# A change to a kernel

A Trainium2 kernel in raw Bass. Each change is traced through the code before it is run; then its result is given, and at the end why.

## The inputs

From the reference program:

~~~python
D_MODEL = 2048
BATCH = 1
SEQ = 256
DEPTH = 1
DIFF_HEADS = 8
DIFF_D = 64
NSA_HEADS = 8
NSA_KV = 2
NSA_GROUP = NSA_HEADS // NSA_KV
NSA_DK = 128
NSA_DV = 128
CMP_LEN = 32
CMP_STRIDE = 16
CMP_HIDDEN = 256
SLC_LEN = 64
SLC_TOPK = 16
WINDOW = 512
N_BUCKETS = 32
MAX_DISTANCE = 128
D_FF = 5632
CONV_W = 3
Q_BLOCK = 128
EPS = 1e-6
NEG = -1e30
FORCE = 1e30
TINY = 1e-30
DIFF_QK = DIFF_HEADS * 2 * DIFF_D
DIFF_V = DIFF_HEADS * 2 * DIFF_D
NSA_Q = NSA_HEADS * NSA_DK
NSA_K = NSA_KV * NSA_DK
NSA_V = NSA_KV * NSA_DV
N_GATES = NSA_HEADS * 3
SPLIT_SIZES = (DIFF_QK, DIFF_QK, DIFF_V, NSA_Q, NSA_K, NSA_V, NSA_K, NSA_V, NSA_K, NSA_V, N_GATES)
IN_COLS = 2 * DIFF_QK + DIFF_V + NSA_Q + 3 * (NSA_K + NSA_V) + N_GATES
MIX_WIDTH = DIFF_HEADS * 2 * DIFF_D + NSA_HEADS * NSA_DV
N_MIXERS = 2
N_A_LAYERS = (DEPTH + N_MIXERS - 1) // N_MIXERS
N_B_LAYERS = DEPTH // N_MIXERS
HGRN_EXPAND = 128
HGRN_HEADS = D_MODEL // HGRN_EXPAND
HGRN_KEY_DIM = HGRN_HEADS * HGRN_EXPAND
def setup_inputs(seed=0):
    out = dict(first_inputs(seed))
    for name, value in second_inputs(seed + 1).items():
        if name != "x":
            out[name + "_2"] = value
    return out
def setup_inputs(seed=0):
    import zlib
    import numpy as np
    out = dict(_drawn_inputs(seed))
    spreads = {}
    factors = {'lambda_q2': 51.384,
     'cmp_pos_k': 8.0,
     'conv_b': 5.499,
     'hgrn_gnorm_2': 16.437,
     'norm_pre_mix_2': 3.585,
     'norm_post_mix_2': 4.931,
     'norm_pre_ffn_2': 4.331,
     'norm_post_ffn_2': 23.139}
    for name, (base, spread) in spreads.items():
        noise = np.random.default_rng([zlib.crc32(name.encode()), seed]).standard_normal(out[name].shape)
        drawn = base * np.exp(spread * noise) if base else spread * noise
        out[name] = __import__('jax').numpy.asarray(drawn.astype(out[name].dtype))
    for name, factor in factors.items():
        out[name] = (out[name] * factor).astype(out[name].dtype)
    return out
~~~

## The kernel

This version passes the check below. Parts that the changes do not touch are left out, as marked.

~~~python
import math
from contextlib import ExitStack
import concourse.bass as bass
from concourse import mybir
ALU = mybir.AluOpType
ACT = mybir.ActivationFunctionType
F32 = mybir.dt.float32
F32R = mybir.dt.float32r
U8 = mybir.dt.uint8
AX = mybir.AxisListType
P = 128
S = 256
NT = S // P
D = 2048
KT = D // P
GC = 512
CK = 2
RING = 4
CPG = KT // CK
# ... lines 20 to 25 left out
NEG = -1e30
TINY = 1e-30
DIFF_H, NSA_H, NSA_KV = 8, 8, 2
NSA_GROUP = NSA_H // NSA_KV
DV, KC, VC, KS, VS, KW, VW = 2048, 4096, 4352, 4608, 4864, 5120, 5376
G0 = 5632
NGATE = 24
IN1 = G0 // GC
CMP_L, CMP_STRIDE, HID = 32, 16, 256
NC_ = (S - CMP_L) // CMP_STRIDE + 1
NCG = NSA_KV * NC_
CMP_LPC = CK * GC // HID
CMP_CH = CMP_L // CMP_LPC
# ... lines 39 to 49 left out
T_KC, T_VC, T_DQ, T_DK, T_NQ, T_KS, T_KW = 0, 2, 4, 12, 20, 28, 30
def bass_two_blocks(nc, T):
    with ExitStack() as ctx:
        def sb(name, shape, dt=F32, where=ctx):
            return where.enter_context(nc.sbuf_tensor(name, shape, dt))
        made = {}
        def sem(name):
            if name not in made:
                made[name] = ctx.enter_context(nc.semaphore(name))
            return made[name]
        raw = sb("raw", [P, RING, CK * GC])
        whi = sb("whi", [P, RING, CK * GC], F32R)
        wlo = sb("wlo", [P, RING, CK * GC], F32R)
        x = sb("x", [P, NT, D])
        ident = sb("ident", [P, P])
# ... lines 65 to 70 left out
        with ExitStack() as r:
            ybuf = sb("ybuf", [P, NT, D], where=r)
            hhi = sb("hhi", [P, FT, S], F32R, r)
            hlo = sb("hlo", [P, FT, S], F32R, r)
        with ExitStack() as r:
            utok = [sb(f"utok{j}", [P, NT, GC], where=r) for j in range(2)]
            cvg = sb("cvg", [P, 4, S], where=r)
            cvu = sb("cvu", [P, 4, S], where=r)
        with ExitStack() as r:
            sqj = sb("sqj", [P, D], where=r)
        with ExitStack() as r:
            ptok = sb("ptok", [P, NT, G0], where=r)
# ... lines 83 to 90 stand in the diff
            hidT = sb("hidT", [P, 2, 2, NCG], where=r)
            kcmpT = sb("kcmpT", [P, NCG], where=r)
            vcmp = sb("vcmp", [NC_, NSA_KV, P], where=r)
            cmask = sb("cmask", [P, 2, NT, NC_], where=r)
            sub = sb("sub", [P, P], where=r)
            lam4 = sb("lam4", [P, 4, 64], where=r)
            lamv = sb("lamv", [P, 8], where=r)
            pc = sb("pc", [P, NT, NSA_H, NC_], where=r)
            pcs = sb("pcs", [P, 4, NT, NSA_H], where=r)
# ... lines 100 to 128 left out
            at = sb("at", [P, HPG, NT, S], where=r)
# ... lines 130 to 137 left out
        sb("hold2", [P, NT * D + 2 * FT * S + 512])
        with ExitStack() as r:
            ahi = sb("ahi", [P, KT, S], F32R, r)
            alo = sb("alo", [P, KT, S], F32R, r)
        with ExitStack() as r:
            blk = sb("blk", [P, 2, CMP_L, NCG], where=r)
        with ExitStack() as r:
# ... lines 145 to 152 stand in the diff
        tp = [ctx.enter_context(nc.psum_tensor(f"tp{i}", [P, 4, S], F32)) for i in range(2)]
        landed = [sem(f"landed{i}") for i in range(RING)]
        hi_done, lo_done, chunk_used = sem("hi_done"), sem("lo_done"), sem("chunk_used")
        group_free = sem("group_free")
        cb, gb = {}, {}
        n = g = 0
        for name, chunks, groups in (("in1", IN1 * CPG, IN1), ("cmp", 2 * CMP_CH, 0), ("out1", NG * CPG, NG),
                                     ("up1", 2 * FG * CPG, 2 * FG), ("down1", NG * DCH, NG),
# ... lines 161 to 166 left out
        def load(sp, n, s, src, kk=CK):
            dst = raw[:, s, :].rearrange("p (k c) -> p k c", k=kk)
            if not (isinstance(n, int) and n < RING):
                sp.wait_ge(lo_done, n - RING + 1)
            sp.dma_start(dst, src).then_inc(landed[s], 16)
        def split_hi(act, n, s, turn):
            act.wait_ge(landed[s], turn)
            if not (isinstance(n, int) and n < RING):
                act.wait_ge(chunk_used, n - RING + 1)
            act.activation(whi[:, s, :], raw[:, s, :], ACT.Copy).then_inc(hi_done, 1)
        def split_lo(dve, n, s):
            dve.wait_ge(hi_done, n + 1)
            dve.tensor_tensor(wlo[:, s, :], raw[:, s, :], whi[:, s, :].bitcast(F32),
                              ALU.subtract).then_inc(lo_done, 1)
        def products(pe, n, s, out, xhi, xlo, k0, nk, ready=None):
            pe.wait_ge(lo_done, n + 1)
            for k in range(CK):
                kt = k0 + k
                if ready:
                    pe.wait_ge(sem("pre_lo"), lo_ready(ready, kt))
                c = slice(k * GC, (k + 1) * GC)
                for t in range(NT):
                    xh, xl = xhi[:, kt, t * P:(t + 1) * P], xlo[:, kt, t * P:(t + 1) * P]
                    pe.matmul(out[:, t, :], xh, whi[:, s, c], start=(kt == 0), stop=False)
                    pe.matmul(out[:, t, :], xh, wlo[:, s, c], start=False, stop=False)
                    mm = pe.matmul(out[:, t, :], xl, whi[:, s, c], start=False, stop=(kt == nk - 1))
            mm.then_inc(chunk_used, 1)
        def group(pe, g):
            if not (isinstance(g, int) and g < 2):
                pe.wait_ge(group_free, g - 1)
        def s_hi(act, ph, i, per, c):
            n = cb[ph] + c + i * per
            split_hi(act, n, c % RING, 16 * (cb[ph] // RING + c // RING + 1) + i * (16 * (per // RING)))
        def s_lo(dve, ph, i, per, c):
            split_lo(dve, cb[ph] + c + i * per, c % RING)
        def s_load(sp, ph, i, per, c, src, kk=CK):
# ... lines 203 to 208 left out
        def pre_pe(pe, ph, src, ready):
            for q in range(4):
# ... lines 211 to 213 left out
                for k in range(4):
                    for t in range(NT):
                        c = (4 * q + k) * P
                        mm = pe.transpose(tp[q % 2][:, k, t * P:(t + 1) * P], src[:, t, c:c + P], ident[:, :])
                mm.then_inc(sem("pre_turned"), 1)
        def pre_act(act, ph, gain):
            for q in range(4):
                act.wait_ge(sem("pre_turned"), 4 * PRE.index(ph) + q + 1)
                for k in range(4):
                    kt = 4 * q + k
# ... lines 224 to 226 left out
        def pre_dve(dve, ph, gain):
            for kt in range(KT):
                dve.wait_ge(sem("pre_hi"), lo_ready(ph, kt | 1))
                turned, hi = tp[kt // 4 % 2][:, kt % 4, :], ahi[:, kt, :].bitcast(F32)
# ... lines 231 to 245 left out
        def sumsq_dve(dve, ph, k):
# ... lines 247 to 250 left out
            dve.reciprocal(rstd[:, k, :], rstd[:, k, :]).then_inc(sem(f"{ph}_rstd"), 1)
# ... lines 252 to 265 left out
        def back_group_dve(dve, ph, i, gg, nch, gain_row):
            dve.wait_ge(sem(f"{ph}_gain"), 16)
            dve.wait_ge(chunk_used, cb[ph] + (gg + 1) * nch + i * (2 * nch))
            a = acc[(gb[ph] + gg) % 2]
            col = i * (2 * GC) + gg * GC
            for t in range(NT):
                dve.tensor_tensor(ybuf[:, t, bass.ds(col, GC)], a[:, t, :], gain_row[:, bass.ds(col, GC)],
                                  ALU.mult).then_inc(sem(f"{ph}_y"), 1)
# ... lines 274 to 314 left out
        BODY = 2 * CPG
# ... lines 316 to 321 left out
        def up_pe(pe, ph):
            def turn(i, half):
                pe.wait_ge(group_free, gb[ph] + half + 1 + i * 2)
                for k in range(4):
                    for t in range(NT):
                        mm = pe.transpose(tp[half][:, k, t * P:(t + 1) * P], utok[half][:, t, k * P:(k + 1) * P],
# ... lines 328 to 343 left out
        def up_act(act, ph, b, x_sem, x_count):
# ... lines 345 to 351 left out
            def centre(i, half):
                act.wait_ge(sem(f"{ph}_uturned{half}"), i + 1)
                act.wait_ge(sem(f"{ph}_hid"), i + 1)
                for k in range(4):
                    ct = i * 4 + (half * FT + k)
                    act.activation(cv[half][:, k, :], tp[half][:, k, :], ACT.Identity,
                                   bias=taps[:, b, 3, bass.ds(ct, 1)],
                                   scale=taps[:, b, 2 - b, bass.ds(ct, 1)]).then_inc(sem(f"{ph}_centre{half}"), 1)
# ... lines 360 to 386 left out
        def up_dve(dve, ph, b):
            cv = (cvg, cvu)
            def convolve(i, half):
                dve.wait_ge(sem(f"{ph}_centre{half}"), i * 4 + 4)
                for j, (tap, d) in enumerate((((1, 1), (0, 2)), ((0, 1), (2, -1)))[b]):
                    if j:
                        dve.wait_ge(sem(f"{ph}_conv{half}"), i * 8 + 4)
                    o = slice(d, S) if d > 0 else slice(0, S + d)
                    u = slice(0, S - d) if d > 0 else slice(-d, S)
                    for k in range(4):
                        ct = i * 4 + (half * FT + k)
                        dve.scalar_tensor_tensor(out=cv[half][:, k, o], in0=tp[half][:, k, u],
                                                 scalar=taps[:, b, tap, bass.ds(ct, 1)], in1=cv[half][:, k, o],
                                                 op0=ALU.mult, op1=ALU.add).then_inc(sem(f"{ph}_conv{half}"), 1)
# ... lines 401 to 413 left out
        def up_pool(pool, ph):
            pool.memset(prime[:, :], 0.0).then_inc(sem(f"{ph}_hid"), 1)
            with pool.Fori(0, FG) as i:
                pool.wait_ge(sem(f"{ph}_nl"), i + 1)
                pool.wait_ge(sem(f"{ph}_conv1"), i * 8 + 8)
                pool.tensor_tensor(cvg[:, :, :], cvg[:, :, :], cvu[:, :, :], ALU.mult).then_inc(sem(f"{ph}_pr"), 1)
# ... lines 420 to 425 left out
        def bcast(ap, at, n):
            a = [list(d) for d in ap.ap]
            return bass.AP(tensor=ap.tensor, offset=ap.offset, ap=a[:at] + [[0, n]] + a[at:])
        def strided(ap, dims):
            return bass.AP(tensor=ap.tensor, offset=ap.offset, ap=[list(ap.ap[0])] + [list(d) for d in dims])
# ... lines 431 to 448 left out
        def setup_pool(pool):
            pool.memset(ident[:, :], 0.0).then_inc(sem("ident"), 1)
            pool.wait_ge(sem("ident"), 1)
            pool.memset(tabaug[N_BUCKETS:N_BUCKETS + 1, :], NEG).then_inc(sem("ident"), 1)
            pool.wait_ge(sem("ident"), 2)
            pool.affine_select(out=ident[:, :], in_=ident[:, :], compare_op=ALU.not_equal, fill=1.0, base=0,
                               pattern=[[-1, P]], channel_multiplier=1).then_inc(sem("ident"), 1)
            pool.dma_start(wg[:, :, :], T["w_in"][0][:, G0:G0 + NGATE].rearrange("(k p) c -> p k c", p=P)).then_inc(mix_in, 16)
            for a, name in enumerate(("cmp_k_w2", "cmp_v_w2")):
                pool.dma_start(w2[:, a, :, :], T[name][0].rearrange("(k p) c -> p k c", p=P)).then_inc(mix_in, 16)
            pool.dma_start(cmask[:, :, :, :], T["cmask"]).then_inc(mix_in, 16)
            pool.dma_start(sub[:, :], bcast(T["diff_subln"][0], 0, P)).then_inc(mix_in, 16)
            for j, name in enumerate(("lambda_q1", "lambda_k1", "lambda_q2", "lambda_k2")):
                pool.dma_start(lam4[:, j, :], bcast(T[name][0], 0, P)).then_inc(mix_in, 16)
# ... lines 463 to 471 left out
        def setup_pe(pe):
            pe.wait_ge(sem("ident"), 3)
            pe.wait_ge(par_in, N_PAR)
            for j in range(8):
                n = P if j == 0 else 2 * FT
                mm = pe.transpose(acc[0][:, j // 4, j % 4 * P:j % 4 * P + n], pst[0:n, j, :], ident[0:n, 0:n])
            mm.then_inc(sem("par_turned"), 1)
            pe.matmul(acc[1][0:16, 0, 0:TOEP], tabaug[:, :], onehot[:, :], start=True, stop=True)\
# ... lines 480 to 485 stand in the diff
            dve.tensor_copy(posT[:, :, :].rearrange("p a k -> p (a k)"), a[:, 0, 4 * KT:P]).then_inc(sem("par_ok"), 1)
            for j in range(1, 8):
                b, tap = (0, j - 1) if j < 5 else (1, j - 5)
                dve.tensor_copy(taps[:, b, tap, :], a[:, j // 4, j % 4 * P:j % 4 * P + 2 * FT]).then_inc(sem("par_ok"), 1)
        def in1_load(sp):
            w = T["w_in"][0]
            def body(i):
                for c in range(BODY):
# ... lines 494 to 499 left out
        def in1_pe(pe):
            pe.wait_ge(sem("par_ok"), 9)
            pe.wait_ge(sem("toep"), 1)
            def half(i, h, ready=None):
                group(pe, h + i * 2)
                for c in range(CPG):
                    cc = h * CPG + c
                    products(pe, cb["in1"] + cc + i * BODY, cc % RING, acc[h], ahi, alo, CK * c, KT, ready)
            half(0, 0, "in1")
            half(0, 1)
# ... lines 510 to 524 stand in the diff
            act.activation(toep[:, :], acc[1][0:16, 0, 0:TOEP], ACT.Copy).then_inc(sem("toep"), 1)
            act.wait_ge(sem("par_ok"), 1)
            pre_act(act, "in1", 0)
            def evacuate(i, h):
                act.wait_ge(chunk_used, cb["in1"] + CPG * (h + 1) + i * BODY)
                for t in range(NT):
                    m = act.activation(ptok[:, t, bass.ds(i * (2 * GC) + h * GC, GC)], acc[h][:, t, :], ACT.Copy,
                                       scale=rstd[:, 0, t:t + 1])
                m.then_inc(group_free, 1)
            def body(i, first):
                for c in range(BODY):
                    s_hi(act, "in1", i, BODY, c)
# ... lines 537 to 543 stand in the diff
                    if c == CPG + 3:
                        evacuate(i, 0)
            body(0, True)
            with act.Fori(1, IN1 // 2) as i:
                body(i, False)
            for c in range(CPG):
# ... lines 550 to 557 stand in the diff
            act.wait_ge(sem("lam_sum"), 2)
            act.activation(lamv[:, 2:4], lamv[:, 0:2], ACT.Exp).then_inc(sem("lam_exp"), 1)
        def in1_dve(dve):
            pre_dve(dve, "in1", 0)
            def body(i, first):
                for c in range(BODY):
                    s_lo(dve, "in1", i, BODY, c)
# ... lines 565 to 571 stand in the diff
                           .then_inc(sem("lam_sum"), 1)
                        dve.wait_ge(sem("lam_sum"), 1)
                        dve.tensor_reduce(lamv[:, 0:2], lam4[:, 0:3:2, :], AX.X, ALU.add).then_inc(sem("lam_sum"), 1)
                        dve.tensor_scalar(sub[:, :], sub[:, :], 1.0 - LAM_INIT, None, ALU.mult).then_inc(sem("sub"), 1)
            body(0, True)
            with dve.Fori(1, IN1 // 2) as i:
                body(i, False)
            for c in range(CPG):
                s_lo(dve, "in1", IN1 // 2, BODY, c)
            dve.wait_ge(sem("lam_exp"), 1)
            dve.scalar_tensor_tensor(out=lamv[:, 4:5], in0=lamv[:, 3:4], scalar=-LAM_INIT, in1=lamv[:, 2:3],
                                     op0=ALU.add, op1=ALU.subtract).then_inc(sem("nlam"), 1)
# ... lines 584 to 589 stand in the diff
                for c in range(CMP_CH):
                    src = T[name][0][c * CMP_LPC * P:(c + 1) * CMP_LPC * P, :].rearrange("(k p) c -> p k c", p=P)
                    s_load(sp, CA, 0, 0, a * CMP_CH + c, src, CMP_LPC)
        def m1_pe(pe):
            pe.wait_ge(group_free, IN1)
            for b in range(8):
                if b == 1:
                    pe.wait_ge(sem("gate"), NT)
                if b >= 2:
                    pe.wait_ge(sem(f"m1_turn_read{b % 2}"), b // 2)
                for k in range(4):
                    for t in range(NT):
# ... lines 602 to 651 stand in the diff
            def turn(u):
# ... lines 653 to 660 stand in the diff
                for m in range(1 if u < 16 else 2):
                    for kt in range(nk // P):
                        c = m * nk + kt * P
                        mm = pe.transpose(flat(u)[:, c:c + P], prb[u % 2][:, m, kt * P:(kt + 1) * P], ident[:, :])
                if u >= 16:
                    mm = pe.transpose(flat(u)[0:NC_, 2 * nk:2 * nk + P], pc[:, qt, h, :], ident[:, :])
# ... lines 667 to 673 stand in the diff
                    for kt in range(nk // P):
                        mm = pe.matmul(o, t[:, kt * P:(kt + 1) * P], ptok[:, kt, DV + h * P:DV + (h + 1) * P],
                                       start=(kt == 0), stop=(kt == nk // P - 1))
                else:
                    g = h // NSA_GROUP
                    for m, v in enumerate((VS, VW)):
                        for kt in range(nk // P):
                            c = m * nk + kt * P
                            pe.matmul(o, t[:, c:c + P], ptok[:, kt, v + g * P:v + (g + 1) * P],
                                      start=(m == 0 and kt == 0), stop=False)
                    mm = pe.matmul(o, t[0:NC_, 2 * nk:2 * nk + P], vcmp[:, g, :], start=False, stop=True)
                mm.then_inc(sem("m1_pv"), 1)
            scores(0)
            scores(1)
            for u in range(UNITS):
                if u + 2 < UNITS:
                    scores(u + 2)
# ... lines 691 to 719 stand in the diff
                h, qt, nk = unit(u)
                act.wait_ge(sem("m1_max"), u + 1)
                if u >= 2:
                    act.wait_ge(sem("m1_turned"), 8 + u - 1)
                for m in range(2):
                    act.activation(prb[u % 2][:, m, 0:nk], scb[u % 2][:, m, 0:nk], ACT.Exp,
                                   bias=nmx[:, u, m:m + 1], accum_out=psm[:, u, m:m + 1]).then_inc(sem("m1_e"), 1)
            def turned(u):
                h, qt, nk = unit(u)
                act.wait_ge(sem("m1_turned"), 8 + u + 1)
                if u >= 2:
                    act.wait_ge(sem("m1_pv"), u - 1)
                if u < 16:
                    m = act.activation(pts[u % 2][:, 0:nk], flat(u)[:, 0:nk], ACT.Copy)
                else:
                    act.activation(pts[u % 2][0:NC_, 2 * nk:2 * nk + P], flat(u)[0:NC_, 2 * nk:2 * nk + P], ACT.Copy)
                    m = act.activation(pts[u % 2][:, 0:2 * nk], flat(u)[:, 0:2 * nk], ACT.Copy)
# ... lines 737 to 743 stand in the diff
                if u < 16:
                    m = act.activation(o, o, ACT.Square, accum_out=dsq[:, qt, h:h + 1])
                m.then_inc(sem("m1_o"), 1)
            exps(0)
            for u in range(UNITS):
                if u + 1 < UNITS:
                    exps(u + 1)
# ... lines 751 to 756 stand in the diff
            outs(UNITS - 1)
        def m1_dve(dve):
            dve.wait_ge(sem("skew_out"), 16)
            for b in range(8):
# ... lines 761 to 767 stand in the diff
                            for lh in range(2):
                                l0 = lh * CMP_STRIDE
                                t = qkT[:, (T_KC, T_VC)[a] + g, l0:l0 + 1]
                                dve.tensor_tensor(
                                    blk[:, a, l0:l0 + CMP_STRIDE, g * NC_:(g + 1) * NC_],
# ... lines 773 to 823 stand in the diff
                dve.tensor_reduce(nmx[:, u, :], scb[u % 2][:, :, 0:nk], AX.X, ALU.max, negate=True)\
                   .then_inc(sem("m1_max"), 1)
            def weights(u):
                h, qt, nk = unit(u)
                p = prb[u % 2]
                dve.wait_ge(sem("m1_e"), 2 * u + 2)
                dve.reciprocal(cof[:, u, :], psm[:, u, :]).then_inc(sem("m1_rc"), 1)
                dve.wait_ge(sem("m1_rc"), u + 1)
                if u < 16:
                    dve.tensor_tensor(cof[:, u, 1:2], cof[:, u, 1:2], lamv[:, 4:5], ALU.mult).then_inc(sem("m1_cf"), 1)
# ... lines 834 to 836 left out
                    dve.scalar_tensor_tensor(out=p[:, 0, 0:nk], in0=p[:, 1, 0:nk], scalar=cof[:, u, 1:2],
                                             in1=p[:, 0, 0:nk], op0=ALU.mult, op1=ALU.add).then_inc(sem("m1_p"), 1)
                else:
                    dve.tensor_tensor(cof[:, u, :], cof[:, u, :], gate[:, qt, 3 * h + 1:3 * h + 3], ALU.mult)\
                       .then_inc(sem("m1_cg"), 1)
                    dve.wait_ge(sem("m1_cg"), u - 15)
                    dve.tensor_scalar(p[:, 0, 0:nk], p[:, 0, 0:nk], cof[:, u, 0:1], None, ALU.mult)
                    dve.tensor_scalar(p[:, 1, 0:nk], p[:, 1, 0:nk], cof[:, u, 1:2], None, ALU.mult)\
                       .then_inc(sem("m1_p"), 1)
            soft(0)
            for u in range(UNITS):
# ... lines 848 to 853 stand in the diff
                       .then_inc(sem("d_ms"), 1)
                if u == 20:
                    dve.wait_ge(sem("d_root"), 1)
                    dve.reciprocal(drs[:, :, :], drs[:, :, :]).then_inc(sem("d_rs"), 1)
                    dve.wait_ge(sem("d_rs"), 1)
                    for t in range(NT):
                        o = mix1[:, t, 0:DIFF_H * P].rearrange("p (h c) -> p h c", h=DIFF_H)
                        dve.tensor_tensor(o, o, bcast(drs[:, t, :], 2, P), ALU.mult).then_inc(sem("d_n"), 1)
                if u in (22, 24):
# ... lines 863 to 865 left out
                    dve.tensor_tensor(o, o, bcast(sub[:, :], 1, DIFF_H), ALU.mult).then_inc(sem("m1_diff"), 1)
# ... lines 867 to 880 left out
        def m2_pe(pe):
            def turn(i, j):
# ... lines 883 to 885 left out
                for k in range(HPG):
                    for t in range(NT):
                        mm = pe.transpose(tp[0][:, k, t * P:(t + 1) * P], stg[:, j, t, k * P:(k + 1) * P], ident[:, :])
                mm.then_inc(sem("m2_turned"), 1)
            def step(i, s):
# ... lines 891 to 897 left out
                if s < 7:
                    for hd in range(HPG):
                        for t in range(NT):
                            for j in range(4):
                                jt = j ^ 1 if s == 6 else j
                                c = (hd * NT + t) * 32
                                mm = pe.matmul(small(s)[32 * j:32 * j + 32, c:c + 32],
                                               k[:, hd, t * P + 32 * j:t * P + 32 * j + 32],
                                               q[:, hd, t * P + 32 * jt:t * P + 32 * jt + 32], start=True, stop=True)
                elif s == 7:
                    for hd in range(HPG):
                        for t in range(NT):
                            for a in range(2):
                                c = (hd * NT + t) * 64
                                mm = pe.matmul(small(s)[64 * a:64 * a + 64, c:c + 64],
# ... lines 913 to 915 left out
                else:
                    for hd in range(HPG):
                        for t in range(NT):
                            c = (hd * NT + t) * P
                            mm = pe.matmul(small(s)[:, c:c + P], k[:, hd, t * P:(t + 1) * P],
                                           q[:, hd, (1 - t) * P:(2 - t) * P], start=True, stop=True)
                mm.then_inc(sem("m2_step"), 1)
            def outs(i):
                pe.wait_ge(sem("m2_at"), i + 1)
                o = small(N_STEP - 1)
                for t in range(NT):
                    for hd in range(HPG):
                        c = (t * HPG + hd) * P
                        for s in range(NT):
                            mm = pe.matmul(o[:, c:c + P], at[:, hd, s, t * P:(t + 1) * P],
                                           vt[:, s, hd * P:(hd + 1) * P], start=(s == 0), stop=(s == NT - 1))
                mm.then_inc(sem("m2_pv"), 1)
# ... lines 933 to 956 left out
        def m2_act(act):
            def full(i, g):
                act.wait_ge(chunk_used, cb[H2] + CPG * (g + 1) + i * HCH)
# ... lines 960 to 1030 left out
        def m2_dve(dve):
# ... lines 1032 to 1040 left out
            def keys(i, j):
# ... lines 1042 to 1254 left out
def _constants():
# ... lines 1256 to 1261 left out
    row = np.where(delta < 0, N_BUCKETS, bucket)
# ... lines 1263 to 1265 left out
    cmask = np.stack([seen, (1 - seen) * np.float32(NEG)], axis=1).astype(np.float32)
    s_ = (np.arange(P) % 32)[:, None, None]
# ... lines 1268 to 1290 left out
~~~

## The check

Each version is built for the chip and then run in the instruction-level simulator with its race detector on. The run must end, and the outputs must be finite and agree with the reference within bounds. A version can fail by a data race, a semaphore race, a deadlock, NaN or inf, wrong values, a read of memory that it has not written, or a refusal by the build. The simulator fills memory that was never written with NaN and refuses most reads of bytes that still belong to an earlier tile.

## Change 1, to the kernel above

~~~diff
--- before.py
+++ after.py
@@ -83,8 +83,10 @@
             qkT = sb("qkT", [P, 32, S], where=r)
             bias = sb("bias", [P, 16, S], where=r)
             wg = sb("wg", [P, KT, NGATE], where=r)
-            wghi = sb("wghi", [P, KT, NGATE], F32R, r)
-            wglo = sb("wglo", [P, KT, NGATE], F32R, r)
+            wghl = sb("wghl", [P, KT, 2, NGATE], F32R, r)
+            gsum = sb("gsum", [2 * NGATE, S], where=r)
+            gfold = sb("gfold", [2 * NGATE, NGATE], where=r)
+            cfold = sb("cfold", [2 * NCG, NCG], where=r)
             gate = sb("gate", [P, NT, NGATE], where=r)
             posT = sb("posT", [P, 2, CMP_L], where=r)
             w2 = sb("w2", [P, 2, 2, P], where=r)
@@ -145,8 +147,8 @@
             scb = [sb(f"scb{j}", [P, 2, S], where=r) for j in range(2)]
             prb = [sb(f"prb{j}", [P, 2, S], where=r) for j in range(2)]
             pts = [sb(f"pts{j}", [P, 5 * P], where=r) for j in range(2)]
-            blkhi = sb("blkhi", [P, 2, CMP_L, NCG], F32R, r)
-            blklo = sb("blklo", [P, 2, CMP_L, NCG], F32R, r)
+            blkhl = sb("blkhl", [P, 2, CMP_L, 2, NCG], F32R, r)
+            csum = sb("csum", [2 * NCG, 2, HID], where=r)
         with ExitStack() as r:
             gbd = sb("gbd", [P, D], where=r)
         acc = [ctx.enter_context(nc.psum_tensor(f"acc{i}", [P, NT, GC], F32)) for i in range(2)]
@@ -480,6 +482,11 @@
               .then_inc(sem("toep_sum"), 1)
         def setup_dve(dve):
             dve.memset(taps[:, 1, 3, :], 0.0)
+            dve.wait_ge(sem("ident"), 3)
+            dve.tensor_tensor(gfold[:, :], ident[0:2 * NGATE, 0:NGATE], ident[0:2 * NGATE, NGATE:2 * NGATE], ALU.add)\
+               .then_inc(sem("fold"), 1)
+            dve.tensor_tensor(cfold[:, :], ident[0:2 * NCG, 0:NCG], ident[0:2 * NCG, NCG:2 * NCG], ALU.add)\
+               .then_inc(sem("fold"), 1)
             dve.wait_ge(sem("par_turned"), 1)
             a = acc[0]
             dve.tensor_copy(gains[:, :, :].rearrange("p a k -> p (a k)"), a[:, 0, 0:4 * KT]).then_inc(sem("par_ok"), 1)
@@ -510,15 +517,24 @@
             with pe.Fori(1, IN1 // 2) as i:
                 half(i, 0)
                 half(i, 1)
-            half(IN1 // 2, 0)
+            group(pe, IN1 - 1)
+            for c in range(CPG):
+                products(pe, cb["in1"] + c + IN1 // 2 * BODY, c % RING, acc[0], ahi, alo, CK * c, KT)
+                if c == 4:
+                    gate_sums(pe)
+            pe.wait_ge(sem("gate_sb"), 1)
+            for t in range(NT):
+                mm = pe.matmul(tp[0][:, 2 * t, 0:NGATE], gsum[:, t * P:(t + 1) * P], gfold[:, :], start=True, stop=True)
+            mm.then_inc(sem("gate_fold"), 1)
+        def gate_sums(pe):
             pe.wait_ge(sem("wg_lo"), 1)
-            for t in range(NT):
-                for kt in range(KT):
-                    xh, xl = ahi[:, kt, t * P:(t + 1) * P], alo[:, kt, t * P:(t + 1) * P]
-                    o = tp[0][:, 2 * t, 0:NGATE]
-                    pe.matmul(o, xh, wghi[:, kt, :], start=(kt == 0), stop=False)
-                    pe.matmul(o, xh, wglo[:, kt, :], start=False, stop=False)
-                    mm = pe.matmul(o, xl, wghi[:, kt, :], start=False, stop=(kt == KT - 1))
+            pe.wait_ge(sem("fold"), 2)
+            for kt in range(KT):
+                both, hi = wghl[:, kt, :, :].rearrange("p a c -> p (a c)"), wghl[:, kt, 0, :]
+                one = (tp[0][0:2 * NGATE, 0, :], both, ahi[:, kt, :])
+                two = (tp[0][0:NGATE, 0, :], hi, alo[:, kt, :])
+                for j, (o, w, a) in enumerate((two, one) if kt == KT - 1 else (one, two)):
+                    mm = pe.matmul(o, w, a, start=(kt == 0 and j == 0), stop=(kt == KT - 1 and j == 1))
             mm.then_inc(sem("gate_sum"), 1)
         def in1_act(act):
             act.wait_ge(sem("toep_sum"), 1)
@@ -537,7 +553,7 @@
                     if first and c == 3:
                         sumsq_act(act, "in1", 0, sem("x_in3"), 16)
                         act.wait_ge(mix_in, N_MIX)
-                        act.activation(wghi[:, :, :], wg[:, :, :], ACT.Copy).then_inc(sem("wg_hi"), 1)
+                        act.activation(wghl[:, :, 0, :], wg[:, :, :], ACT.Copy).then_inc(sem("wg_hi"), 1)
                         act.wait_ge(sem("in1_rstd"), 1)
                     if not first and c == 3:
                         evacuate(i - 1, 1)
@@ -550,8 +566,10 @@
                 s_hi(act, "in1", IN1 // 2, BODY, c)
                 if c == 3:
                     evacuate(IN1 // 2 - 1, 1)
+            act.wait_ge(sem("gate_sum"), 1)
+            act.activation(gsum[:, :], tp[0][0:2 * NGATE, 0, :], ACT.Copy).then_inc(sem("gate_sb"), 1)
             evacuate(IN1 // 2, 0)
-            act.wait_ge(sem("gate_sum"), 1)
+            act.wait_ge(sem("gate_fold"), 1)
             for t in range(NT):
                 act.activation(gate[:, t, :], tp[0][:, 2 * t, 0:NGATE], ACT.Sigmoid, scale=rstd[:, 0, t:t + 1])\
                    .then_inc(sem("gate"), 1)
@@ -565,7 +583,7 @@
                     if first and c == 3:
                         sumsq_dve(dve, "in1", 0)
                         dve.wait_ge(sem("wg_hi"), 1)
-                        dve.tensor_tensor(wglo[:, :, :], wg[:, :, :], wghi[:, :, :].bitcast(F32), ALU.subtract)\
+                        dve.tensor_tensor(wghl[:, :, 1, :], wg[:, :, :], wghl[:, :, 0, :].bitcast(F32), ALU.subtract)\
                            .then_inc(sem("wg_lo"), 1)
                         dve.wait_ge(mix_in, N_MIX)
                         dve.tensor_tensor(lam4[:, 0:3:2, :], lam4[:, 0:3:2, :], lam4[:, 1:4:2, :], ALU.mult)\
@@ -584,6 +602,10 @@
         UNITS = 2 * (DIFF_H + NSA_H)
         def unit(u):
             return (u % 16) // 2, u % 2, P * (u % 2 + 1)
+        cps = [tp[a][:, 2:4, :].rearrange("p k t -> p (k t)") for a in range(2)]
+        def unit_out(u):
+            c = (3 if u < 16 else 7) * P
+            return tp[u % 2][:, :, :].rearrange("p k t -> p (k t)")[:, c:c + P]
         CA = "cmp"
         def m1_load(sp):
             for a, name in enumerate(("cmp_k_w1", "cmp_v_w1")):
@@ -602,50 +624,65 @@
                         c = TURN[4 * b + k]
                         mm = pe.transpose(tp[(b + 1) % 2][:, k, t * P:(t + 1) * P], ptok[:, t, c:c + P], ident[:, :])
                 mm.then_inc(sem("m1_turned"), 1)
-            for a in range(2):
-                pe.wait_ge(sem("blk_lo"), a + 1)
-                for c in range(CMP_CH):
-                    n = cb[CA] + a * CMP_CH + c
-                    pe.wait_ge(lo_done, n + 1)
-                    for k in range(CMP_LPC):
-                        l = c * CMP_LPC + k
+            pe.wait_ge(sem("m1_turn_read0"), 4)
+            pe.wait_ge(sem("m1_turn_read1"), 4)
+            def hidden(c):
+                a = c // CMP_CH
+                if c % CMP_CH == 0:
+                    pe.wait_ge(sem("blk_lo"), a + 1)
+                n = cb[CA] + c
+                pe.wait_ge(lo_done, n + 1)
+                for k in range(CMP_LPC):
+                    l = c % CMP_CH * CMP_LPC + k
+                    cc = slice(k * HID, (k + 1) * HID)
+                    both, hi = blkhl[:, a, l, :, :].rearrange("p a c -> p (a c)"), blkhl[:, a, l, 0, :]
+                    one = (cps[a][0:2 * NCG, 0:HID], both, whi[:, n % RING, cc])
+                    two = (cps[a][0:NCG, 0:HID], hi, wlo[:, n % RING, cc])
+                    for j, (o, b_, w) in enumerate((two, one) if l == CMP_L - 1 else (one, two)):
+                        mm = pe.matmul(o, b_, w, start=(l == 0 and j == 0), stop=(l == CMP_L - 1 and j == 1))
+                mm.then_inc(chunk_used, 1)
+            def compress(u):
+                if u < CMP_CH:
+                    hidden(2 * u)
+                    hidden(2 * u + 1)
+                if u == 8:
+                    pe.wait_ge(sem("cmp_sum"), 2)
+                    for a in range(2):
                         for ht in range(2):
-                            o = acc[a][:, ht, 0:NCG]
-                            cc = slice(k * HID + ht * P, k * HID + (ht + 1) * P)
-                            pe.matmul(o, whi[:, n % RING, cc], blkhi[:, a, l, :], start=(l == 0), stop=False)
-                            pe.matmul(o, whi[:, n % RING, cc], blklo[:, a, l, :], start=False, stop=False)
-                            mm = pe.matmul(o, wlo[:, n % RING, cc], blkhi[:, a, l, :], start=False,
-                                           stop=(l == CMP_L - 1))
-                    mm.then_inc(chunk_used, 1)
-            pe.wait_ge(sem("cmp_hid"), 4)
-            for ht in range(2):
-                pe.matmul(acc[0][:, 0, 0:NCG], w2[:, 0, ht, :], hidT[:, 0, ht, :], start=(ht == 0), stop=(ht == 1))
-            for g in range(NSA_KV):
-                for ht in range(2):
-                    mm = pe.matmul(acc[0][0:NC_, 1, g * P:(g + 1) * P], hidT[:, 1, ht, g * NC_:(g + 1) * NC_],
-                                   w2[:, 1, ht, :], start=(ht == 0), stop=(ht == 1))
-            mm.then_inc(sem("cmp_kv"), 1)
-            pe.wait_ge(sem("cmp_kv_ok"), 2)
-            for qt in range(NT):
-                for h in range(NSA_H):
-                    g, c = h // NSA_GROUP, (qt * NSA_H + h) * NC_
-                    mm = pe.matmul(acc[1][:, 0, c:c + NC_], qkT[:, T_NQ + h, qt * P:(qt + 1) * P],
-                                   kcmpT[:, g * NC_:(g + 1) * NC_], start=True, stop=True)
-            mm.then_inc(sem("cmp_sc"), 1)
+                            mm = pe.matmul(cps[a][:, ht * NCG:(ht + 1) * NCG], csum[:, a, ht * P:(ht + 1) * P],
+                                           cfold[:, :], start=True, stop=True)
+                    mm.then_inc(sem("cmp_fold"), 1)
+                if u == 10:
+                    pe.wait_ge(sem("cmp_hid"), 2)
+                    for ht in range(2):
+                        pe.matmul(cps[0][:, 2 * P:2 * P + NCG], w2[:, 0, ht, :], hidT[:, 0, ht, :],
+                                  start=(ht == 0), stop=(ht == 1))
+                    for g in range(NSA_KV):
+                        for ht in range(2):
+                            mm = pe.matmul(cps[0][0:NC_, g * P:(g + 1) * P], hidT[:, 1, ht, g * NC_:(g + 1) * NC_],
+                                           w2[:, 1, ht, :], start=(ht == 0), stop=(ht == 1))
+                    mm.then_inc(sem("cmp_kv"), 1)
+                if u == 11:
+                    pe.wait_ge(sem("cmp_kv_ok"), 2)
+                    for qt in range(NT):
+                        for h in range(NSA_H):
+                            g, c = h // NSA_GROUP, (qt * NSA_H + h) * NC_
+                            mm = pe.matmul(cps[1][:, c:c + NC_], qkT[:, T_NQ + h, qt * P:(qt + 1) * P],
+                                           kcmpT[:, g * NC_:(g + 1) * NC_], start=True, stop=True)
+                    mm.then_inc(sem("cmp_sc"), 1)
             def scores(u):
                 h, qt, nk = unit(u)
-                if u < 2:
-                    pe.wait_ge(sem("pc_sc"), 2)
+                if u >= 2:
+                    pe.wait_ge(sem("m1_sb"), u - 1)
+                if u < 16:
+                    for m in range(2):
+                        r = slice(64 * m, 64 * m + 64)
+                        mm = pe.matmul(acc[u % 2][:, m, 0:nk], qkT[r, T_DQ + h, qt * P:(qt + 1) * P],
+                                       qkT[r, T_DK + h, 0:nk], start=True, stop=True)
                 else:
-                    pe.wait_ge(sem("m1_sb"), u - 1)
-                for m in range(2):
-                    if u < 16:
-                        r = slice(64 * m, 64 * m + 64)
-                        q, k = qkT[r, T_DQ + h, qt * P:(qt + 1) * P], qkT[r, T_DK + h, 0:nk]
-                    else:
-                        q = qkT[:, T_NQ + h, qt * P:(qt + 1) * P]
-                        k = qkT[:, (T_KS, T_KW)[m] + h // NSA_GROUP, 0:nk]
-                    mm = pe.matmul(acc[u % 2][:, m, 0:nk], q, k, start=True, stop=True)
+                    keys = strided(qkT[:, T_KS + h // NSA_GROUP, 0:1], [[(T_KW - T_KS) * S, 2], [1, nk]])
+                    mm = pe.matmul(acc[u % 2][:, 0, 0:2 * nk].rearrange("p (m k) -> p m k", m=2),
+                                   qkT[:, T_NQ + h, qt * P:(qt + 1) * P], keys, start=True, stop=True)
                 mm.then_inc(sem("m1_sc"), 1)
             def flat(u):
                 return tp[u % 2][:, :, :].rearrange("p k t -> p (k t)")
@@ -653,8 +690,6 @@
                 h, qt, nk = unit(u)
                 if u >= 2:
                     pe.wait_ge(sem("m1_o"), u - 1)
-                else:
-                    pe.wait_ge(sem(f"m1_turn_read{1 - u}"), 4)
                 pe.wait_ge(sem("m1_p"), u + 1)
                 if u >= 16:
                     pe.wait_ge(sem("pc"), 1)
@@ -667,7 +702,7 @@
                 mm.then_inc(sem("m1_turned"), 1)
             def weighted(u):
                 h, qt, nk = unit(u)
-                o = flat(u)[:, 7 * P:8 * P]
+                o = unit_out(u)
                 pe.wait_ge(sem("m1_pt"), u + 1)
                 t = pts[u % 2]
                 if u < 16:
@@ -691,29 +726,39 @@
                 turn(u)
                 if u >= 1:
                     weighted(u - 1)
+                compress(u)
             weighted(UNITS - 1)
         def m1_act(act):
             act.wait_ge(sem("skew_out"), 16)
             for b in range(0, 8, 2):
                 act.wait_ge(sem("m1_turned"), b + 1)
                 act.activation(qkT[:, 4 * b:4 * b + 4, :], tp[1][:, :, :], ACT.Copy).then_inc(sem("m1_turn_read0"), 1)
-                if b == 0:
+            for a in range(2):
+                act.wait_ge(sem("blk"), 4 * a + 4)
+                act.activation(blkhl[:, a, :, 0, :], blk[:, a, :, :], ACT.Copy).then_inc(sem("blk_hi"), 1)
+            s_hi(act, CA, 0, 0, 0)
+            s_hi(act, CA, 0, 0, 1)
+            def compress(u):
+                if u < CMP_CH - 1:
+                    s_hi(act, CA, 0, 0, 2 * u + 2)
+                    s_hi(act, CA, 0, 0, 2 * u + 3)
+                if u == 7:
+                    act.wait_ge(chunk_used, cb[CA] + 2 * CMP_CH)
                     for a in range(2):
-                        act.wait_ge(sem("blk"), 4 * a + 4)
-                        act.activation(blkhi[:, a, :, :], blk[:, a, :, :], ACT.Copy).then_inc(sem("blk_hi"), 1)
-            for c in range(2 * CMP_CH):
-                s_hi(act, CA, 0, 0, c)
-            for a in range(2):
-                act.wait_ge(chunk_used, cb[CA] + (a + 1) * CMP_CH)
-                for ht in range(2):
-                    act.activation(hidT[:, a, ht, :], acc[a][:, ht, 0:NCG], ACT.Gelu_apprx_tanh)\
-                       .then_inc(sem("cmp_hid"), 1)
-            act.wait_ge(sem("cmp_kv"), 1)
-            act.activation(kcmpT[:, :], acc[0][:, 0, 0:NCG], ACT.Copy).then_inc(sem("cmp_kv_ok"), 1)
-            act.activation(vcmp[:, :, :].rearrange("p g c -> p (g c)"), acc[0][0:NC_, 1, 0:2 * P], ACT.Copy)\
-               .then_inc(sem("cmp_kv_ok"), 1)
-            act.wait_ge(sem("pc_sub"), 1)
-            act.activation(pc[:, :, :, :], pc[:, :, :, :], ACT.Exp).then_inc(sem("pc_exp"), 1)
+                        act.activation(csum[:, a, :], cps[a][0:2 * NCG, 0:HID], ACT.Copy).then_inc(sem("cmp_sum"), 1)
+                if u == 9:
+                    act.wait_ge(sem("cmp_fold"), 1)
+                    for a in range(2):
+                        act.activation(hidT[:, a, :, :].rearrange("p h c -> p (h c)"), cps[a][:, 0:2 * NCG],
+                                       ACT.Gelu_apprx_tanh).then_inc(sem("cmp_hid"), 1)
+                if u == 10:
+                    act.wait_ge(sem("cmp_kv"), 1)
+                    act.activation(kcmpT[:, :], cps[0][:, 2 * P:2 * P + NCG], ACT.Copy).then_inc(sem("cmp_kv_ok"), 1)
+                    act.activation(vcmp[:, :, :].rearrange("p g c -> p (g c)"), cps[0][0:NC_, 0:2 * P], ACT.Copy)\
+                       .then_inc(sem("cmp_kv_ok"), 1)
+                if u == 13:
+                    act.wait_ge(sem("pc_sub"), 1)
+                    act.activation(pc[:, :, :, :], pc[:, :, :, :], ACT.Exp).then_inc(sem("pc_exp"), 1)
             def flat(u):
                 return tp[u % 2][:, :, :].rearrange("p k t -> p (k t)")
             def exps(u):
@@ -737,7 +782,7 @@
                 m.then_inc(sem("m1_pt"), 1)
             def outs(u):
                 h, qt, nk = unit(u)
-                o = flat(u)[:, 7 * P:8 * P]
+                o = unit_out(u)
                 act.wait_ge(sem("m1_pv"), u + 1)
                 c = (0 if u < 16 else DIFF_H * P) + h * P
                 m = act.activation(mix1[:, qt, c:c + P], o, ACT.Copy)
@@ -751,6 +796,7 @@
                 turned(u)
                 if u >= 1:
                     outs(u - 1)
+                compress(u)
                 if u == 18:
                     act.wait_ge(sem("d_ms"), 1)
                     act.activation(drs[:, :, :], dsq[:, :, :], ACT.Sqrt).then_inc(sem("d_root"), 1)
@@ -761,7 +807,7 @@
                 if b % 2:
                     dve.wait_ge(sem("m1_turned"), b + 1)
                     dve.tensor_copy(qkT[:, 4 * b:4 * b + 4, :], tp[0][:, :, :]).then_inc(sem("m1_turn_read1"), 1)
-                if b == 1:
+                if b == 3:
                     dve.wait_ge(sem("m1_turn_read0"), 1)
                     for a in range(2):
                         for g in range(NSA_KV):
@@ -773,51 +819,61 @@
                                     strided(t, [[1, CMP_STRIDE], [CMP_STRIDE, NC_]]),
                                     strided(posT[:, a, l0:l0 + 1], [[1, CMP_STRIDE], [0, NC_]]), ALU.add)\
                                    .then_inc(sem("blk"), 1)
-                    for a in range(2):
-                        dve.wait_ge(sem("blk_hi"), a + 1)
-                        dve.wait_ge(sem("blk"), 4 * a + 4)
-                        dve.tensor_tensor(blklo[:, a, :, :], blk[:, a, :, :], blkhi[:, a, :, :].bitcast(F32),
-                                          ALU.subtract).then_inc(sem("blk_lo"), 1)
-            for c in range(2 * CMP_CH):
-                s_lo(dve, CA, 0, 0, c)
-            dve.wait_ge(sem("cmp_sc"), 1)
-            for qt in range(NT):
-                s_ = acc[1][:, 0, qt * NSA_H * NC_:(qt + 1) * NSA_H * NC_].rearrange("p (h c) -> p h c", h=NSA_H)
-                dve.scalar_tensor_tensor(out=pc[:, qt, :, :], in0=s_, scalar=P ** -0.5,
-                                         in1=bcast(cmask[:, 1, qt, :], 1, NSA_H), op0=ALU.mult, op1=ALU.add)\
-                   .then_inc(sem("pc_sc"), 1)
+            for a in range(2):
+                dve.wait_ge(sem("blk_hi"), a + 1)
+                dve.wait_ge(sem("blk"), 4 * a + 4)
+                dve.tensor_tensor(blkhl[:, a, :, 1, :], blk[:, a, :, :], blkhl[:, a, :, 0, :].bitcast(F32),
+                                  ALU.subtract).then_inc(sem("blk_lo"), 1)
+            s_lo(dve, CA, 0, 0, 0)
+            s_lo(dve, CA, 0, 0, 1)
             w_ = pc[:, :, :, :].rearrange("p n h c -> p (n h) c")
             st = [pcs[:, j, :, :].rearrange("p n h -> p (n h)") for j in range(4)]
             def wide(a):
                 return bcast(a, 2, NC_)
-            dve.wait_ge(sem("pc_sc"), 2)
-            dve.tensor_reduce(st[0], w_, AX.X, ALU.max).then_inc(sem("pc_max"), 1)
-            dve.wait_ge(sem("pc_max"), 1)
-            dve.tensor_tensor(w_, w_, wide(st[0]), ALU.subtract).then_inc(sem("pc_sub"), 1)
-            dve.wait_ge(sem("pc_exp"), 1)
-            for qt in range(NT):
-                dve.tensor_tensor(pc[:, qt, :, :], pc[:, qt, :, :], bcast(cmask[:, 0, qt, :], 1, NSA_H), ALU.mult)\
-                   .then_inc(sem("pc_mask"), 1)
-            dve.wait_ge(sem("pc_mask"), 2)
-            dve.tensor_reduce(st[1], w_, AX.X, ALU.add).then_inc(sem("pc_st"), 1)
-            dve.wait_ge(sem("pc_st"), 1)
-            dve.tensor_scalar(st[1], st[1], TINY, None, ALU.max).then_inc(sem("pc_st"), 1)
-            dve.wait_ge(sem("pc_st"), 2)
-            dve.reciprocal(st[2], st[1]).then_inc(sem("pc_st"), 1)
-            dve.wait_ge(sem("pc_st"), 3)
-            dve.wait_ge(sem("gate"), NT)
-            dve.tensor_tensor(pcs[:, 3, :, :], pcs[:, 2, :, :], gate[:, :, 0:NGATE:3], ALU.mult).then_inc(sem("pc_st"), 1)
-            dve.wait_ge(sem("pc_st"), 4)
-            dve.tensor_tensor(w_, w_, wide(st[3]), ALU.mult).then_inc(sem("pc"), 1)
+            def compress(u):
+                if u < CMP_CH - 1:
+                    s_lo(dve, CA, 0, 0, 2 * u + 2)
+                    s_lo(dve, CA, 0, 0, 2 * u + 3)
+                if u == 12:
+                    dve.wait_ge(sem("cmp_sc"), 1)
+                    for qt in range(NT):
+                        s_ = cps[1][:, qt * NSA_H * NC_:(qt + 1) * NSA_H * NC_].rearrange("p (h c) -> p h c", h=NSA_H)
+                        dve.scalar_tensor_tensor(out=pc[:, qt, :, :], in0=s_, scalar=P ** -0.5,
+                                                 in1=bcast(cmask[:, 1, qt, :], 1, NSA_H), op0=ALU.mult, op1=ALU.add)\
+                           .then_inc(sem("pc_sc"), 1)
+                    dve.wait_ge(sem("pc_sc"), 2)
+                    dve.tensor_reduce(st[0], w_, AX.X, ALU.max).then_inc(sem("pc_max"), 1)
+                    dve.wait_ge(sem("pc_max"), 1)
+                    dve.tensor_tensor(w_, w_, wide(st[0]), ALU.subtract).then_inc(sem("pc_sub"), 1)
+                if u == 14:
+                    dve.wait_ge(sem("pc_exp"), 1)
+                    for qt in range(NT):
+                        dve.tensor_tensor(pc[:, qt, :, :], pc[:, qt, :, :], bcast(cmask[:, 0, qt, :], 1, NSA_H), ALU.mult)\
+                           .then_inc(sem("pc_mask"), 1)
+                    dve.wait_ge(sem("pc_mask"), 2)
+                    dve.tensor_reduce(st[1], w_, AX.X, ALU.add).then_inc(sem("pc_st"), 1)
+                    dve.wait_ge(sem("pc_st"), 1)
+                    dve.tensor_scalar(st[1], st[1], TINY, None, ALU.max).then_inc(sem("pc_st"), 1)
+                    dve.wait_ge(sem("pc_st"), 2)
+                    dve.reciprocal(st[2], st[1]).then_inc(sem("pc_st"), 1)
+                    dve.wait_ge(sem("pc_st"), 3)
+                    dve.wait_ge(sem("gate"), NT)
+                    dve.tensor_tensor(pcs[:, 3, :, :], pcs[:, 2, :, :], gate[:, :, 0:NGATE:3], ALU.mult)\
+                       .then_inc(sem("pc_st"), 1)
+                    dve.wait_ge(sem("pc_st"), 4)
+                    dve.tensor_tensor(w_, w_, wide(st[3]), ALU.mult).then_inc(sem("pc"), 1)
             dve.wait_ge(sem("bias_in"), 16)
             dve.wait_ge(sem("nlam"), 1)
+            dve.wait_ge(sem("blk_lo"), 2)
             def soft(u):
                 h, qt, nk = unit(u)
                 dve.wait_ge(sem("m1_sc"), u + 1)
                 if u >= 2:
                     dve.wait_ge(sem("m1_e"), 2 * u - 2)
                 b = bias[:, h + (0 if u < 16 else DIFF_H), S - nk:S]
-                dve.scalar_tensor_tensor(out=scb[u % 2][:, :, 0:nk], in0=acc[u % 2][:, :, 0:nk],
+                dve.scalar_tensor_tensor(out=scb[u % 2][:, :, 0:nk],
+                                         in0=acc[u % 2][:, :, 0:nk] if u < 16 else
+                                         acc[u % 2][:, 0, 0:2 * nk].rearrange("p (m k) -> p m k", m=2),
                                          scalar=(64 if u < 16 else P) ** -0.5, in1=bcast(b, 1, 2),
                                          op0=ALU.mult, op1=ALU.add).then_inc(sem("m1_sb"), 1)
                 dve.wait_ge(sem("m1_sb"), u + 1)
@@ -848,6 +904,7 @@
                 if u + 1 < UNITS:
                     soft(u + 1)
                 weights(u)
+                compress(u)
                 if u == 17:
                     dve.wait_ge(sem("m1_o"), 16)
                     dve.tensor_scalar(dsq[:, :, :], dsq[:, :, :], 1.0 / P, EPS, ALU.mult, ALU.add)\
~~~

### Trace

1. Hunks in order.
- `wghi`/`wglo` become one `wghl` of the same bytes; `gsum`, `gfold`, `cfold` are added in the mixer region.
- `blkhi`/`blklo` become `blkhl`; `csum` is added.
- `setup_dve` builds the two folds (semaphore `fold`).
- `in1_pe` puts `gate_sums` inside the last group, then a fold (`gate_sum`, `gate_sb`, `gate_fold`, `tp[0]`).
- ACT and DVE follow with `wghl` and `gsum`.
- `cps` and `unit_out` place compression in the second bank of each `tp`.
- `m1_pe`, `m1_act` and `m1_dve` interleave compression into the unit loop. `scores` for u >= 16 becomes one matmul.

2. Space. `blk` opens its own stack, and so does the `scb` group, so both start at the same bytes as `ahi`. `blk` takes 2*32*30*4 = 7680 B. In the other group `scb` and `prb` end at 8192, `pts` at 13312, `blkhl` (15360) at 28672, `csum` at 30720. `ahi`+`alo` took 32768, so the group stays below that. The mixer region grows by 256+24+30 = 310 floats. `hold2` reserves NT*D+2*FT*S+512 floats; with 44 tiles for `FT` (D_FF/128) that is 27136. The printed tensors come to 26490 before the change, 26800 after. Lines 100 to 128 are left out, so that total cannot be formed; it stays a residual risk.

3. Does `soft(0)` write `scb[0]` over live `blk` bytes? `blk` lies under `scb` and most of `prb`. Its readers are ACT's copy (`blk_hi`) and DVE's subtract, which waits `blk_hi` a+1. DVE then executes `dve.wait_ge(sem("blk_lo"), 2)` before `soft(0)`, so both readers have completed. ACT's `prb` write follows `m1_max`, which is later still. The overlay is safe.

4. Can `blk` or `blkhl` overwrite `ahi` while `gate_sums` reads it? DVE's `blk` write waits `m1_turn_read0` 1, which follows `m1_turned` from PE's b = 0. The Trainium skill's TensorE page has matmuls completing in program order, so every `ahi` read is over.

5. Folds. `ident[0:60, 0:30] + ident[0:60, 30:60]` has a one at row j, column i for j = i and j = 30+i; the 48-row version is alike. Both inputs start at partition 0, and DVE waits `ident` 3, the last Pool increment. PE reaches the folds behind `fold` 2. Values and writers agree.

6. Gate accumulation. At kt 0 `one` comes first with start, over rows 0:48, so it clears quadrants 0 and 1. `two` adds to rows 0:24. At kt 15 the order flips and `one` carries stop. The PSUM page's clear covers bank times written quadrants, so the larger output has to come first, as it does. Rows 0:24 hold hi*hi + alo*hi, rows 24:48 hold ahi*wglo: the old three products. Moving operand 256 columns, output 1 KiB in one bank.

7. Is `tp[0]` free then, and can the gate hang? `half(0, 0, "in1")` waited `pre_lo` for each kt, after the `tp` reads. `gate_sums` after c = 4 needs only `wg_lo` and `fold`. ACT issues all eight `s_hi` and the evacuation at c = 3, then waits `gate_sum`; none of that needs `gate_fold`. PE finishes its chunks and waits `gate_sb`. The fold overwrites `tp[0]` only after ACT's copy; `gate` waits `gate_fold`; b = 1 waits `gate` NT. `group(pe, 10)` equals the old `group` of `half(5, 0)`. No cycle.

8. Turning. PE now waits `m1_turn_read0` 4 and `m1_turn_read1` 4 before `scores(0)`. ACT increments at b = 0, 2, 4, 6 and DVE at 1, 3, 5, 7, each without waiting on compression first. `blk` at b = 3 waits only `m1_turn_read0` 1. All of `qkT` is written, and `tp` is drained, which covers the wait removed from `turn`.

9. Banks for units 0 to 15. Each `tp` is 4 KiB, two banks. `turn` uses columns 0:256 and `unit_out` 384:512, both bank 0; compression uses 512:1024. Now transposes and the output share a bank: can ACT read while PE writes it? `weighted(u)` waits `m1_pt` u+1, after ACT's read; `turn(u+2)` waits `m1_o` u+1, after `outs(u)` including its in-place Square. Different parity means different tensors. No collision.

10. Hidden accumulation. CMP_LPC = 4, CMP_CH = 8, so units 0..7 run chunks 0..15, a = 0 in 0..3 and a = 1 in 4..7. At l = 0 `one` starts over 60 rows; at l = 31 `two` precedes `one` with stop. Nothing else writes bank 1 meanwhile. Each `hidden` raises `chunk_used` once, 16 in all, as before.

11. Ring liveness. ACT's `compress(u)` splits 2u+2 and 2u+3; the latter waits `chunk_used` cb+2u, met by PE's `compress(u-1)`. PE's `hidden(2u)` needs DVE's `compress(u-1)`. First trip: chunks 0 and 1 are split before the loop. Middle, u = 4: ACT needs count cb+8, PE delivered it in unit 3. Last, u = 6: chunks 14, 15. DVE's `compress(u)` waits ACT's, which waits `outs(u-1)`, hence PE's `weighted(u-1)` after `turn(u)`, needing `weights(u)`, already issued by DVE. It terminates.

12. Tail of compression. ACT u = 7 waits count cb+16 and copies `csum`; PE u = 8 waits `cmp_sum` 2 and folds to columns 0:60; ACT u = 9 applies Gelu to `hidT`; PE u = 10 waits `cmp_hid` 2, writes columns 0:256 and 256:286; ACT u = 10 copies; PE u = 11 writes 240 columns of `cps[1]`; DVE u = 12 reads; ACT u = 13 exponentiates; DVE u = 14 finishes `pc`. Later starts in these banks clear bits only of finished groups, so the data stays. Each producer stands one loop position before its waiter, or earlier in the same unit.

13. Units 16 on. `turn(16)` waits `pc` 1, so `cps[1]` has been read before `turn(17)` reaches columns 512:640. `unit_out` returns to 896:1024. The new keys step (30-28)*256 = 512 elements inside one partition, `T_KS+g` then `T_KW+g`; the output is at most 512 fp32, exactly one bank. `soft` reads `acc[u % 2][:, 0, 0:2 * nk]` with the same split. `scores(u)` still waits `m1_sb` u-1; for u < 2 `group_free` IN1 covers `acc`.

14. Weighing. No fault was found. The riskiest new access is `scb` over `blk`, closed by the wait on `blk_lo` 2. What remains is the unprinted end of the mixer region against `hold2`, and operand rules for F32R with 30 or 24 stationary columns, on which the Trainium skill does not say. The forecast is a pass.

Verdict before the run: it passes the check (chance of passing: 80 in 100).

### Result

The version passed the check.

## Why change 1 passed

A near version failed with a data race:

~~~text
PsumBankConflict: PSUM bank conflict (core 0): PE WRITE(acc0) and the earlier PE WRITE(acc0) both use PSUM bank 0, partitions 0-31, and nothing orders them: the earlier instruction is PE instruction #1196 and engine PE is only synchronized with PE instructions through #1195. PSUM collision: two Tensor Engine matmuls from different row tiles (stationary operands at SBUF partitions 0 and 64, tiling mode 64x128) write the same PSUM bank quadrant (partitions 0-127 and 0-127) without ordering. The PE array runs different row tiles of one tiling mode concurrently; on trn2 this is NRT error 1004 (PSUM_COLLISION) at 4 or more fp32 columns per matmul and silently wrong sums at 1-2 columns.
[cut]
~~~

From that version to this one (the hunks that bear on the fault; 7 others are left out):

~~~diff
--- before.py
+++ after.py
@@ -603,4 +603,8 @@
         def unit(u):
             return (u % 16) // 2, u % 2, P * (u % 2 + 1)
+        cps = [tp[a][:, 2:4, :].rearrange("p k t -> p (k t)") for a in range(2)]
+        def unit_out(u):
+            c = (3 if u < 16 else 7) * P
+            return tp[u % 2][:, :, :].rearrange("p k t -> p (k t)")[:, c:c + P]
         CA = "cmp"
         def m1_load(sp):
@@ -633,6 +637,6 @@
                     cc = slice(k * HID, (k + 1) * HID)
                     both, hi = blkhl[:, a, l, :, :].rearrange("p a c -> p (a c)"), blkhl[:, a, l, 0, :]
-                    one = (acc[a][0:2 * NCG, 1, 0:HID], both, whi[:, n % RING, cc])
-                    two = (acc[a][0:NCG, 1, 0:HID], hi, wlo[:, n % RING, cc])
+                    one = (cps[a][0:2 * NCG, 0:HID], both, whi[:, n % RING, cc])
+                    two = (cps[a][0:NCG, 0:HID], hi, wlo[:, n % RING, cc])
                     for j, (o, b_, w) in enumerate((two, one) if l == CMP_L - 1 else (one, two)):
                         mm = pe.matmul(o, b_, w, start=(l == 0 and j == 0), stop=(l == CMP_L - 1 and j == 1))
@@ -674,5 +678,5 @@
                     for m in range(2):
                         r = slice(64 * m, 64 * m + 64)
-                        mm = pe.matmul(acc[u % 2][:, 0, m * nk:(m + 1) * nk], qkT[r, T_DQ + h, qt * P:(qt + 1) * P],
+                        mm = pe.matmul(acc[u % 2][:, m, 0:nk], qkT[r, T_DQ + h, qt * P:(qt + 1) * P],
                                        qkT[r, T_DK + h, 0:nk], start=True, stop=True)
                 else:
@@ -869,5 +873,6 @@
                 b = bias[:, h + (0 if u < 16 else DIFF_H), S - nk:S]
                 dve.scalar_tensor_tensor(out=scb[u % 2][:, :, 0:nk],
-                                         in0=acc[u % 2][:, 0, 0:2 * nk].rearrange("p (m k) -> p m k", m=2),
+                                         in0=acc[u % 2][:, :, 0:nk] if u < 16 else
+                                         acc[u % 2][:, 0, 0:2 * nk].rearrange("p (m k) -> p m k", m=2),
                                          scalar=(64 if u < 16 else P) ** -0.5, in1=bcast(b, 1, 2),
                                          op0=ALU.mult, op1=ALU.add).then_inc(sem("m1_sb"), 1)
~~~

For units below 16, `scores` issues two 64-row matmuls back to back, with `r = slice(64 * m, 64 * m + 64)`, so their stationary operands start at SBUF partitions 0 and 64: two row tiles of the array. Nothing waits between them. The rule comes from the message and also stands on the Trainium skill's PSUM page: row tiles of one tiling mode run concurrently and must not write one bank quadrant unordered.

This version writes `acc[u % 2][:, m, 0:nk]`. Each `m` is 512 fp32, one 2 KiB bank, so the two products land in different banks, and `soft` reads `acc[u % 2][:, :, 0:nk]` to match.

The near version wrote `acc[u % 2][:, 0, m * nk:(m + 1) * nk]`: disjoint columns, one bank. Its message reports two PE writes of `acc0` in bank 0 from partitions 0 and 64, mode 64x128. That is likely the pair of unit 0, the first such pair to write `acc[0]`. Its compression used bank 1 of `acc`, which had pushed the scores into bank 0; `cps` in bank 1 of `tp` frees it again, and `unit_out` moves the early units' output out of that bank.

From unit 16 a single 128-row matmul covers both key sets, so one bank is sound there. The earlier kernel also used `acc[u % 2][:, m, 0:nk]`. The chip was not run.

The trace in hindsight. The forecast was right. The trace never weighed the row-tile hazard: step 9 settles banks only within `tp`, step 13 only the scores from unit 16 on, and the two 64-row matmuls below 16 are passed over. So the pass was reached without closing the risk that broke the near version. What it did close holds: steps 9 to 12 show compression alone in the second `tp` bank, with its waits met. Step 2 left its total open because of left-out lines, and step 7's "after the `tp` reads" also rests on some. The build and simulator accepting the version settles both its doubts, space and narrow F32R operands, for the check only.

To carry over. When a change moves or merges PSUM outputs, find matmuls of one tiling mode whose stationary operands start at different row tiles, such as partitions 0 and 64, and check that those issued with nothing ordering them do not write one bank quadrant; disjoint columns of one bank do not separate them.
